# Dilated-attention layer: banded natural-group logits, a third PSUM bank for probability transposes, and merged value matmuls in attend

A Trainium2 kernel in raw Bass, reviewed for correctness before it was run.

## The reference

~~~python
import math
import jax, jax.numpy as jnp
from jax import lax
import numpy as np
D_MODEL = 1024
BATCH = 1
SEQ = 512
DEPTH = 2
N_MIXERS = 2
EXPAND = 2
D_INNER = EXPAND * D_MODEL
EPS = 1e-6
HG_DK = 128
HG_HEADS = D_INNER // HG_DK
HG_DV = D_INNER // HG_HEADS
HG_CHUNK = 32
ATT_HEAD_DIM = 128
ATT_HEADS = D_INNER // ATT_HEAD_DIM
DILATED_GROUPS = ((128, 1), (512, 4), (2048, 16))
N_GROUPS = len(DILATED_GROUPS)
ATT_BLOCK = 128
N_BUCKETS = 32
MAX_DISTANCE = 2048
N_A = (DEPTH + 1) // 2
N_B = DEPTH // 2
ATT_IN_COLS = (3 * N_GROUPS + 1) * D_INNER
HG_IN_COLS = 4 * D_INNER
kernel_name = "hgrn2_dilated_swa_interleaved_hybrid"
def rmsnorm(x, g):
    xf = x.astype(jnp.float32)
    y = xf * lax.rsqrt(jnp.mean(xf * xf, axis=-1, keepdims=True) + EPS)
    return (y * g.astype(jnp.float32)).astype(x.dtype)
def proj_cols(u, w, start, width):
    return u @ w[:, start:start + width]
def hgrn2_mixer(u, w_in, lb, norm_g, w_out):
    B, S, _ = u.shape
    W = D_INNER
    q = proj_cols(u, w_in, 0, W)
    f_pre = proj_cols(u, w_in, W, W)
    i_in = proj_cols(u, w_in, 2 * W, W)
    gate = proj_cols(u, w_in, 3 * W, W)
    f = lb + (1.0 - lb) * jax.nn.sigmoid(f_pre.astype(jnp.float32))
    log_f = jnp.log(f)
    k = 1.0 - f
    n_chunks = S // HG_CHUNK
    def chunks(t):
        t = t.astype(jnp.float32).reshape(B, n_chunks, HG_CHUNK, HG_HEADS, -1)
        return t.transpose(1, 0, 3, 2, 4)
    causal = jnp.tril(jnp.ones((HG_CHUNK, HG_CHUNK), dtype=bool))
    def step(state, xs):
        q_c, k_c, lf_c, v_c = xs
        b = jnp.cumsum(lf_c, axis=2)
        b_last = b[:, :, -1:, :]
        q_dec = q_c * jnp.exp(b)
        scores = jnp.einsum('bhcd,bhsd->bhcs', q_dec, k_c * jnp.exp(-b))
        scores = jnp.where(causal, scores, 0.0)
        o = (jnp.einsum('bhcs,bhse->bhce', scores, v_c)
             + jnp.einsum('bhcd,bhde->bhce', q_dec, state))
        state = (jnp.exp(b_last[:, :, 0, :])[..., None] * state
                 + jnp.einsum('bhcd,bhce->bhde', k_c * jnp.exp(b_last - b), v_c))
        return state, o
    s0 = jnp.zeros((B, HG_HEADS, HG_DK, HG_DV), jnp.float32)
    _, o = lax.scan(step, s0, (chunks(q), chunks(k), chunks(log_f), chunks(i_in)))
    o = o.transpose(1, 0, 3, 2, 4).reshape(B, S, HG_HEADS, HG_DV)
    o = o * lax.rsqrt(jnp.mean(o * o, axis=-1, keepdims=True) + EPS)
    o = o.reshape(B, S, D_INNER) * norm_g.astype(jnp.float32)
    y = o * jax.nn.silu(gate.astype(jnp.float32))
    return y.astype(u.dtype) @ w_out
def t5_bucket(dist):
    max_exact = N_BUCKETS // 2
    df = jnp.maximum(dist, 1).astype(jnp.float32)
    large = max_exact + (jnp.log(df / max_exact) / math.log(MAX_DISTANCE / max_exact)
                         * (N_BUCKETS - max_exact)).astype(jnp.int32)
    large = jnp.minimum(large, N_BUCKETS - 1)
    return jnp.where(dist < max_exact, dist, large)
def dilated_group(q, k, v, bias_table, window, dilation):
    B, S, H, E = q.shape
    d = dilation
    L = S // d
    n_blk = -(-L // ATT_BLOCK)
    Lp = n_blk * ATT_BLOCK
    sub_window = window // d
    def by_residue(t):
        t = t.reshape(B, L, d, H, E).transpose(0, 2, 1, 3, 4)
        return jnp.pad(t, ((0, 0), (0, 0), (0, Lp - L), (0, 0), (0, 0)))
    def banded(t):
        t = jnp.pad(t, ((0, 0), (0, 0), (ATT_BLOCK, 0), (0, 0), (0, 0)))
        t = t.reshape(B, d, n_blk + 1, ATT_BLOCK, H, E)
        return jnp.concatenate([t[:, :, :-1], t[:, :, 1:]], axis=3)
    qb = by_residue(q).reshape(B, d, n_blk, ATT_BLOCK, H, E)
    kb = banded(by_residue(k))
    vb = banded(by_residue(v))
    a = jnp.arange(ATT_BLOCK)[:, None]
    c = jnp.arange(2 * ATT_BLOCK)[None, :]
    rel = ATT_BLOCK + a - c
    band = (rel >= 0) & (rel <= sub_window)
    kpos = (jnp.arange(n_blk)[:, None, None] - 1) * ATT_BLOCK + c[None]
    mask = band[None] & (kpos >= 0)
    bucket = t5_bucket(jnp.maximum(rel, 0) * d)
    bias = bias_table[bucket].astype(jnp.float32).transpose(2, 0, 1)
    s = jnp.einsum('brnqhe,brnkhe->brnhqk', qb, kb,
                   preferred_element_type=jnp.float32) * (E ** -0.5) + bias
    s = jnp.where(mask[None, None, :, None], s, -1e30)
    m = jnp.max(s, axis=-1, keepdims=True)
    p = jnp.exp(s - m)
    den = jnp.sum(p, axis=-1)
    o = jnp.einsum('brnhqk,brnkhe->brnqhe', p, vb.astype(jnp.float32))
    o = o / den.transpose(0, 1, 2, 4, 3)[..., None]
    lse = (m[..., 0] + jnp.log(den)).transpose(0, 1, 2, 4, 3)
    o = o.reshape(B, d, Lp, H, E)[:, :, :L].transpose(0, 2, 1, 3, 4).reshape(B, S, H, E)
    lse = lse.reshape(B, d, Lp, H)[:, :, :L].transpose(0, 2, 1, 3).reshape(B, S, H)
    return o, lse
def dilated_attention_mixer(u, w_in, rel_bias, w_out):
    B, S, _ = u.shape
    W = D_INNER
    outs, lses = [], []
    for g, (window, dilation) in enumerate(DILATED_GROUPS):
        base = 3 * g * W
        q = proj_cols(u, w_in, base, W).reshape(B, S, ATT_HEADS, ATT_HEAD_DIM)
        k = proj_cols(u, w_in, base + W, W).reshape(B, S, ATT_HEADS, ATT_HEAD_DIM)
        v = proj_cols(u, w_in, base + 2 * W, W).reshape(B, S, ATT_HEADS, ATT_HEAD_DIM)
        table = rel_bias[:, g * ATT_HEADS:(g + 1) * ATT_HEADS]
        o, lse = dilated_group(q, k, v, table, window, dilation)
        outs.append(o)
        lses.append(lse)
    wts = jax.nn.softmax(jnp.stack(lses, axis=0), axis=0)
    o = jnp.einsum('gbsh,gbshe->bshe', wts, jnp.stack(outs, axis=0)).reshape(B, S, W)
    gate = proj_cols(u, w_in, 3 * N_GROUPS * W, W)
    y = o * jax.nn.silu(gate.astype(jnp.float32))
    return y.astype(u.dtype) @ w_out
def setup_inputs(seed: int = 0) -> dict:
    key = jax.random.key(seed)
    ks = jax.random.split(key, 10)
    f32 = jnp.float32
    x = jax.random.normal(ks[0], (BATCH, SEQ, D_MODEL), f32)
    ln_g = 1.0 + 0.02 * jax.random.normal(ks[1], (DEPTH, D_MODEL), f32)
    hg_w_in = jax.random.normal(ks[2], (N_A, D_MODEL, HG_IN_COLS), f32) * D_MODEL ** -0.5
    hg_lb_logits = 0.1 * jax.random.normal(ks[3], (DEPTH + 1, D_INNER), f32)
    hg_norm_g = 1.0 + 0.02 * jax.random.normal(ks[4], (N_A, D_INNER), f32)
    hg_w_out = jax.random.normal(ks[5], (N_A, D_INNER, D_MODEL), f32) * D_INNER ** -0.5
    att_w_in = jax.random.normal(ks[6], (N_B, D_MODEL, ATT_IN_COLS), f32) * D_MODEL ** -0.5
    att_w_out = jax.random.normal(ks[7], (N_B, D_INNER, D_MODEL), f32) * D_INNER ** -0.5
    rel_bias = 0.2 * jax.random.normal(ks[8], (N_BUCKETS, N_GROUPS * ATT_HEADS), f32)
    final_g = 1.0 + 0.02 * jax.random.normal(ks[9], (D_MODEL,), f32)
    return {"x": x, "ln_g": ln_g, "hg_w_in": hg_w_in, "hg_lb_logits": hg_lb_logits,
            "hg_norm_g": hg_norm_g, "hg_w_out": hg_w_out, "att_w_in": att_w_in,
            "att_w_out": att_w_out, "rel_bias": rel_bias, "final_g": final_g}
def reference(x, ln_g, hg_w_in, hg_lb_logits, hg_norm_g, hg_w_out, att_w_in, att_w_out,
              rel_bias, final_g):
    lower_bounds = jnp.cumsum(jax.nn.softmax(hg_lb_logits.astype(jnp.float32), axis=0), axis=0)
    h = x
    for i in range(DEPTH):
        u = rmsnorm(h, ln_g[i])
        j = i // N_MIXERS
        if i % N_MIXERS == 0:
            y = hgrn2_mixer(u, hg_w_in[j], lower_bounds[i], hg_norm_g[j], hg_w_out[j])
        else:
            y = dilated_attention_mixer(u, att_w_in[j], rel_bias, att_w_out[j])
        h = h + y.astype(h.dtype)
    return rmsnorm(h, final_g)
_drawn_inputs = setup_inputs
def setup_inputs(seed=0):
    import zlib
    import numpy as np
    out = dict(_drawn_inputs(seed))
    spreads = {}
    factors = {}
    for name, (base, spread) in spreads.items():
        noise = np.random.default_rng([zlib.crc32(name.encode()), seed]).standard_normal(out[name].shape)
        drawn = base * np.exp(spread * noise) if base else spread * noise
        out[name] = __import__('jax').numpy.asarray(drawn.astype(out[name].dtype))
    for name, factor in factors.items():
        out[name] = (out[name] * factor).astype(out[name].dtype)
    return out
~~~

## The kernel before

This version passed the check below.

Parts that the change does not touch are left out, as marked.

~~~python
from contextlib import ExitStack
import numpy as np
import concourse.bass as bass
from concourse import mybir
F32 = mybir.dt.float32
F32R = mybir.dt.float32r
ALU = mybir.AluOpType
ACT = mybir.ActivationFunctionType
AX = mybir.AxisListType
ds = bass.ds
P = 128
S = 512
D = 1024
W = 2048
KT = D // P
H = W // P
HQ = 4
NQ = H // HQ
ST = S // P
CH = 32
NC = P // CH
GROUPS = 3
RES = 4
BUCKETS = 32
EPS = 1e-6
QSCALE = float(P) ** -0.5
MASKED = -1e30
LN_MAX = 2.0 ** 63
SLOTS = 4
TW = 1024
BANKS = 3
EXT = 384
# ... lines 33 to 65 left out
HG = Layer(0, 0, 0, 3, 1)
AT = Layer(HG.tiles, HG.events, 3 * NQ * HG.groups, 7, GROUPS)
HG_COLS = (1 * W, 0 * W, 3 * W)
AT_COLS = (0, W, 3 * W, 4 * W, 6 * W, 7 * W, 9 * W)
HG_VALUE = (2 * W,)
AT_VALUE = (2 * W, 5 * W, 8 * W)
F_, Q_, G_ = 0, 1, 2
Q0, K0, Q1, K1, Q2, K2, GA = range(7)
LINKS_HG = 4 * 5
LINKS_AT = 4 * 8
CLASSES = 4
MEM = P // CLASSES
PAIR = P + MEM
TILES = [(0, 0)] + [(b, c) for b in range(1, ST) for c in (b - 1, b)] + [(r, g) for g in (1, 2) for r in range(RES)]
NATURAL = 2 * ST - 1
TURNED = NATURAL + RES
BATCHES = [range(i, min(i + 4, TURNED)) for i in range(0, TURNED, 4)]
def program(nc, x, ln_g, hg_w_in, hg_lb, hg_norm, hg_w_out, at_w_in, at_w_out, rel_bias, final_g,
            consts, classes, onehot, relmask, out):
    ctx = ExitStack()
    with ctx:
        def sb(name, shape, dt=F32):
            return ctx.enter_context(nc.sbuf_tensor(name, shape, dt))
        def sem(name):
            return ctx.enter_context(nc.semaphore(name))
# ... lines 91 to 94 left out
        ext_dram = nc.dram_tensor("ext_rows", [GROUPS, H, EXT], F32, kind="Internal").ap()
        bias_dram = nc.dram_tensor("bias_tiles", [H, P, 4 * P], F32, kind="Internal").ap()
        nat_dram = nc.dram_tensor("natural_stats", [2, S], F32, kind="Internal").ap()
        res_dram = nc.dram_tensor("residue_stats", [2, S], F32, kind="Internal").ap()
        ident = sb("ident", [P, P])
        causal = sb("causal", [P, P])
        restart = sb("restart", [P, S])
# ... lines 102 to 106 left out
        eps = sb("eps", [P, 1])
        u = {"hi": sb("u_hi", [P, KT, S], F32R), "lo": sb("u_lo", [P, KT, S], F32R)}
        hT = sb("hT", [P, KT, S])
        raw = sb("raw", [P, SLOTS, TW])
        w = {"hi": sb("w_hi", [P, SLOTS, TW], F32R), "lo": sb("w_lo", [P, SLOTS, TW], F32R)}
        y = {"hi": sb("y_hi", [P, HQ, S], F32R), "lo": sb("y_lo", [P, HQ, S], F32R)}
        v_sb = [sb(f"v{g}", [P, ST, S]) for g in range(GROUPS)]
        y_f = sb("y_f", [P, S])
        eg = sb("eg", [P, S])
        sg = sb("sg", [P, S])
        tmp = sb("tmp", [P, 2, S])
        osq_hi, osq_lo = sb("osq_hi", [P, S], F32R), sb("osq_lo", [P, S], F32R)
        osq = {"hi": osq_hi[:, :], "lo": osq_lo[:, :]}
        rstd = sb("rstd", [P, S])
        rows = sb("rows", [P, 10, S])
        ef, fg, kk, lnf, bb, eb, enb, kend, spare_row, sT = [rows[:, i, :] for i in range(10)]
        sq_sum = rows[:, 0, :]
        qx = sb("qx", [P, ST, NC + 1, NC, CH])
        aft = sb("aft", [P, S])
        tail = sb("tail", [P, ST, NC + 1])
        undo = sb("undo", [P, ST, NC])
        kT = sb("kT", [P, ST - 1, P])
        state = sb("state", [P, ST - 1, P])
        qk = sb("qk", [P, 6, S])
        flat_rows = rows[:, :, :].rearrange("p a b -> p (a b)")
        pT = flat_rows[:, 0:len(TILES) * P].rearrange("p (a b) -> p a b", b=P)
        probs = flat_rows[:, 4 * S:8 * S].rearrange("p (a b) -> p a b", b=2 * P)
        bias_n = sb("bias_n", [P, 2 * P])
        bias_r = sb("bias_r", [P, PAIR])
        same_class = sb("same_class", [P, CLASSES])
        staged_v = rows[:, 8:10, :]
        stat = sb("stat", [P, 2, 2, ST])
        stat_o = sb("stat_o", [P, 2, 2, ST])
        negm = sb("negm", [P, 2 * ST])
        both = sb("both", [P, 2, 2, ST])
        merge = sb("merge", [P, 2, 2, ST])
        share = sb("share", [P, 2, ST])
        cols = sb("cols", [P, 16])
        nat = [v_sb[1 + t // 2][:, 2 * (t % 2):2 * (t % 2) + 2, :] for t in range(ST)]
        spare = [qk[:, 0:2, :], qk[:, 2:4, :], qk[:, 4:6, :], rows[:, 8:10, :]]
        prow = probs[:, :, :].rearrange("p a b -> p (a b)")
        onehot_sb = pT[:, :, :].rearrange("p a b -> p (a b)")[0:BUCKETS, 0:GROUPS * EXT]
        qx_flat = qx[:, :, :, :, :].rearrange("p a r j c -> p (a r j c)")
        relmask_sb = qx_flat[0:H, 0:GROUPS * EXT]
        ext_sb = qx_flat[0:H, GROUPS * EXT:2 * GROUPS * EXT]
        def q_steps(b, r, j, n):
            at = ((b * (NC + 1) + r) * NC + j) * CH
            return bass.AP(qx_flat.tensor, qx_flat.offset + at, [list(qx_flat.ap[0]), [(NC + 1) * CH, n], [1, CH]])
        relb_sb = bias_n[0:BUCKETS, 0:GROUPS * H]
        fg_bc = v_sb[0][:, 0:2, :].rearrange("p a b -> p (a b)")
        proj = [ctx.enter_context(nc.psum_tensor(f"proj{i}", [P, S], F32)) for i in range(BANKS)]
        inner = [ctx.enter_context(nc.psum_tensor(f"inner{i}", [P, S], F32)) for i in range(5)]
        p_sc, p_kT, p_U, p_O, p_ss = inner
        p_S = inner[0:2]
        p_T = (inner[2], inner[4])
        x_loaded = [sem(f"x_loaded{i}") for i in range(ST)]
        const_loaded = [sem(f"const_loaded{i}") for i in range(9)]
        loaded = [sem(f"loaded{i}") for i in range(SLOTS)]
        bank_free = [sem(f"bank_free{i}") for i in range(BANKS)]
        def sems(names):
            return [sem(n) for n in names.split()]
        ones_ready, ones_r_ready, eps_ready, x_T, x_copied = sems("ones_ready ones_r_ready eps_ready x_T x_copied")
        x_squared, x_rstd_step, x_rstd, diag_ready, rstd_spread = sems("x_squared x_rstd_step x_rstd diag_ready rstd_spread")
        param_T, param_ready, lb_step, lb_exp = sems("param_T param_ready lb_step lb_exp")
        ext_done, ext_ready, ext_stored, bias_stored = sems("ext_done ext_ready ext_stored bias_stored")
        sp_met, pool_met = sems("sp_met pool_met")
        hi_ready, w_ready, value_tile_done, proj_done = sems("hi_ready w_ready value_tile_done proj_done")
        raw_hi_ready, raw_ready = sems("raw_hi_ready raw_ready")
        sq_ready, sq_added, feature_sums = sems("sq_ready sq_added feature_sums")
        rcol_step, rcol_ready, rstd_step = sems("rcol_step rcol_ready rstd_step")
        rstd_ready, u_made, u_hi_ready, u_ready = sems("rstd_ready u_made u_hi_ready u_ready")
        link_hg, link_at = sems("link_hg link_at")
        sigf_bounded, sigf_step, sigf_ready = sems("sigf_bounded sigf_step sigf_ready")
        sigma_bounded, sigma_step, sigma_ready = sems("sigma_bounded sigma_step sigma_ready")
        f_ready, lnf_ready, b_ready, eb_ready = sems("f_ready lnf_ready b_ready eb_ready")
        q_ready, keys_ready, scores_done, sT_ready = sems("q_ready keys_ready scores_done sT_ready")
        kend_ready = sem("kend_ready")
        kT_done, kT_ready, U_done, state_ready = sems("kT_done kT_ready U_done state_ready")
        squared, osq_hi_ready, osq_ready = sems("squared osq_hi_ready osq_ready")
        osum_done, orstd_step, orstd_ready = sems("osum_done orstd_step orstd_ready")
        O_done, y_made, y_hi_ready, y_ready = sems("O_done y_made y_hi_ready y_ready")
        nat_done, res_done, nat_logits = sems("nat_done res_done nat_logits")
        res_logits, nat_probs, res_probs, bias_used = sems("res_logits nat_probs res_probs bias_used")
        stat_a, stat_b, merge_in, merge_exp = sems("stat_a stat_b merge_in merge_exp")
        scaled, T_done, T_even, T_odd = sems("scaled T_done T_even T_odd")
        spread_out = sem("spread_out")
        v_moved = [sem(f"v_moved{i}") for i in range(2)]
# ... lines 194 to 198 left out
        def quads(eng, body):
            with eng.Fori(0, NQ - 1) as q:
                body(q, False)
            body(NQ - 1, True)
        def wait_turn(eng, met, signal, value):
            eng.wait_ge(signal, value)
# ... lines 205 to 221 left out
        def value_bank(layer, q, e):
            first = 0 if q is None else layer.heads
            if layer is AT and q is None and e < ST:
                return inner[e]
            if layer is AT and q is None and e == 2 * ST - 1:
                return inner[ST]
            if (layer is AT or q is None) and e == first + ST - 1:
                return inner[0]
            return proj[layer.event(q, e)[1]]
        def final_bank(t, half):
            return inner[t] if half == 0 else inner[ST] if t == 0 else proj[t - 1]
        FIRST_HALVES = ST * KT // 2
        def second_half(t):
# ... lines 235 to 237 left out
        def _(sp):
# ... lines 239 to 248 left out
            def load_after(layer, q, n, last):
                number, slot, _ = layer.tile(q, n)
                ahead = n + SLOTS
                if q is None:
                    where = (None, "value", ahead // 4, ahead % 4) if ahead < layer.pro else \
                        (0, *layer.kind(ahead - layer.pro, False))
                elif ahead < layer.quad_tiles(last):
                    what = layer.kind(ahead, last)
                    where = (q + 1 if what[0] == "value" else q, *what)
                elif not last:
                    where = (q + 1, *layer.kind(ahead - layer.T, False))
                elif layer is HG:
                    where, layer = (None, "value", 0, ahead - layer.quad_tiles(last)), AT
                else:
# ... lines 263 to 267 left out
            load_x(0)
            sp.dma_start(ident[:, :], consts[:, 0:P]).then_inc(const_loaded[0], 16)
            for t in range(1, ST):
                load_x(t)
# ... lines 272 to 282 left out
            for layer in (HG, AT):
                for n in range(layer.pro):
                    load_after(layer, None, n, False)
                if layer is HG:
                    sp.wait_ge(ext_ready, GROUPS)
# ... lines 288 to 341 left out
        def _(pe):
# ... lines 343 to 348 left out
            def head_tile(layer, q, n, half):
                number, slot, _ = layer.tile(q, n)
# ... lines 351 to 359 left out
            def values(layer, q, group, s, half):
# ... lines 361 to 365 left out
                for i in range(2 * half, 2 * half + 2):
                    number, slot, _ = layer.tile(q, first + i)
# ... lines 368 to 379 left out
            def value_step(layer, group, k, s):
                number, slot, _ = layer.tile(None, 4 * group + k // 2)
# ... lines 382 to 401 left out
            def feature_sum():
                pe.wait_ge(sq_added, KT - 1)
                nc.tensor.matmul(p_ss[:, :], ones[:, :], sq_sum[:, :], start=True, stop=True).then_inc(feature_sums, 1)
            def bias_rows():
                pe.wait_ge(const_loaded[5], 16)
                pe.wait_ge(const_loaded[7], 16)
                for g in range(GROUPS):
                    nc.tensor.matmul(inner[1 + g][0:H, 0:EXT], relb_sb[:, g * H:(g + 1) * H],
                                     onehot_sb[:, g * EXT:(g + 1) * EXT], start=True, stop=True).then_inc(ext_done, 1)
            def out_column(layer, q, tile, event, c, heads):
                number, slot, _ = layer.tile(q, tile)
# ... lines 413 to 415 left out
                for k in heads:
                    if c == 0:
                        pe.wait_ge(y_ready, (0 if layer is HG else H) + head(q, k) + 1)
                    at = (2 * k + c % 2) * P
                    ins = split_matmuls(proj[bank], lambda a: w[a][:, slot, at:at + P],
                                        lambda b: y[b][:, k, :], k == heads[0], k == heads[-1])
                ins.then_inc(proj_done, 1)
# ... lines 423 to 430 left out
            def final_transpose(t, k):
                nc.tensor.transpose(final_bank(t, k // 4)[:, (k % 4) * P:(k % 4 + 1) * P],
                                    hT[:, k, t * P:(t + 1) * P], ident[:, :]).then_inc(fin_T, 1)
            def out_projection(layer, q, last):
                tile = layer.heads + (0 if last else layer.pro)
# ... lines 436 to 444 left out
            for i in range(ST * KT):
# ... lines 446 to 448 left out
                if i >= 16 and i % 4 == 0:
                    pe.wait_ge(x_copied, i // 4 - 3)
                nc.tensor.transpose(inner[(i // 4) % 4][:, (i % 4) * P:(i % 4 + 1) * P],
                                    nat[t][:, k // 4, (k % 4) * P:(k % 4 + 1) * P], ident[:, :]).then_inc(x_T, 1)
            for i in (1, 2, 3):
                pe.wait_ge(const_loaded[i], 16)
            nc.tensor.transpose(proj[0][:, 0:80], prow[0:80, 0:P], ident[0:80, 0:80]).then_inc(param_T, 1)
            pe.wait_ge(diag_ready, 1)
            nc.tensor.matmul(p_ss[:, :], ones[:, :], y_f[:, :], start=True, stop=True).then_inc(rstd_spread, 1)
            pe.wait_ge(param_ready, 1)
            for k in range(KT):
# ... lines 460 to 464 left out
            def scores(g):
                pe.wait_ge(keys_ready, g + 1)
                for b in range(ST):
                    for c in range(NC):
                        own = slice(c * CH, (c + 1) * CH)
                        to = p_sc[own, b * P + c * CH:(b + 1) * P].rearrange("p (j c) -> p j c", c=CH)
                        ins = nc.tensor.matmul(to, aft[:, b * P + c * CH:b * P + (c + 1) * CH],
                                               q_steps(b, 0, c, NC - c), start=True, stop=True)
                ins.then_inc(scores_done, 1)
                pe.wait_ge(kend_ready, g + 1)
                for b in range(ST - 1):
                    ins = nc.tensor.transpose(p_kT[:, b * P:(b + 1) * P], kend[:, b * P:(b + 1) * P], ident[:, :])
                ins.then_inc(kT_done, 1)
            def updates(g, h):
                pe.wait_ge(kT_ready, g + 1)
                for b in range(ST - 1):
                    ins = nc.tensor.matmul(p_U[:, b * P:(b + 1) * P], kT[:, b, :], v_sb[0][:, b, h * P:(h + 1) * P],
                                           start=True, stop=True)
                ins.then_inc(U_done, 1)
            def outputs(g, h):
# ... lines 485 to 487 left out
                for b in range(ST):
                    s = slice(b * P, (b + 1) * P)
                    ins = nc.tensor.matmul(p_O[:, s], v_sb[0][:, b, h * P:(h + 1) * P], sT[:, s],
                                           start=True, stop=(b == 0))
                    if b:
                        ins = nc.tensor.matmul(p_O[:, s].rearrange("p (j c) -> p j c", c=CH), state[:, b - 1, :],
                                               q_steps(b, 1, 0, NC), start=False, stop=True)
                ins.then_inc(O_done, 1)
            def norm_sum(g):
                pe.wait_ge(osq_ready, g + 1)
                nc.tensor.matmul(p_ss[:, :], ones_r[:, :], osq["hi"], start=True, stop=False)
                nc.tensor.matmul(p_ss[:, :], ones_r[:, :], osq["lo"], start=False, stop=True).then_inc(osum_done, 1)
            def recurrence(g, h, half):
                if half == 0:
                    scores(g)
                elif half == 1:
                    updates(g, h)
                elif half == 2:
                    outputs(g, h)
                elif half == 3:
                    norm_sum(g)
            def hg_body(q, last):
                for h in range(HQ):
                    for half in range(2 * HG.per_head):
                        head_tile(HG, q, HG.per_head * h + half // 2, half % 2)
                        if h:
                            recurrence(head(q, h - 1), h - 1, half)
                for half in range(KT):
                    if last:
                        out_column(HG, q, HG.heads + half // 2, HG.heads + half, half, range(HQ - 1))
                    else:
                        values(HG, q, 0, half // 2, half % 2)
                    recurrence(head(q, HQ - 1), HQ - 1, half)
                out_projection(HG, q, last)
            quads(pe, hg_body)
            for k in range(KT):
                if k == KT - 1:
                    feature_sum()
                for s in range(ST):
                    if k or s >= 2:
                        value_step(AT, 0, k, s)
            for k in range(KT):
                for s in range(ST):
                    value_step(AT, 1, k, s)
            for s in range(ST):
                for half in range(2):
                    values(AT, None, 2, s, half)
            def natural_logits(q, h):
                wait_emptied(pe, AT, q, 7 * h + K0)
                for b in range(ST):
                    lo = max(b - 1, 0) * P
                    n = (b + 1) * P - lo
                    bank = p_S[b // 2]
                    at = (b % 2) * 2 * P
                    ins = nc.tensor.matmul(bank[:, at:at + n], qk[:, 0, b * P:(b + 1) * P], qk[:, 1, lo:lo + n],
                                           start=True, stop=True)
                    if b % 2:
                        ins.then_inc(nat_done, 1)
            def residue_logits(g, q, h):
                wait_emptied(pe, AT, q, 7 * h + K2)
                pe.wait_ge(nat_logits, g + 1)
                for r in range(RES):
                    for c in range(CLASSES):
                        own, s = slice(c * MEM, (c + 1) * MEM), slice(r * P + c * MEM, r * P + (c + 1) * MEM)
                        at = ((r % 2) * 2 + 1) * P
                        nc.tensor.matmul(p_S[r // 2][own, at:at + MEM], qk[:, 4, s], qk[:, 5, s], start=True, stop=True)
                for r in range(RES):
                    s = slice(r * P, (r + 1) * P)
                    at = (r % 2) * 2 * P
                    ins = nc.tensor.matmul(p_S[r // 2][:, at:at + P], qk[:, 2, s], qk[:, 3, s], start=True, stop=True)
                    if r % 2:
                        ins.then_inc(res_done, 1)
            def transposes(g, batches):
                for n in batches:
                    if n < 2:
                        pe.wait_ge(scaled, 2 * g + n + 1)
                    if n == 2:
                        pe.wait_ge(T_even, 2 * g + 1)
                    for i in BATCHES[n]:
                        b, c = TILES[i]
                        if i < NATURAL:
                            src = probs[:, b, (c - b + 1 if b else 0) * P:(c - b + 2 if b else 1) * P]
                        else:
                            src = probs[:, ST + b, 0:P]
                        ins = nc.tensor.transpose(p_T[n % 2][:, (i % 4) * P:(i % 4 + 1) * P], src, ident[:, :])
                    ins.then_inc(T_done, 1)
            def attend(g, h):
                pe.wait_ge(T_even, 2 * g + 2)
                pe.wait_ge(T_odd, g + 1)
                pe.wait_ge(spread_out, g + 1)
                if h == 0:
                    for moved in v_moved:
                        pe.wait_ge(moved, (g // HQ + 1) * 2 * 16 * CLASSES)
                by_class = p_O[:, :].rearrange("p (m c r) -> p r c m", c=CLASSES, r=RES)
                for i, (b, c) in enumerate(TILES):
                    if i < NATURAL:
                        vals, o = v_sb[0][:, c, h * P:(h + 1) * P], p_O[:, b * P:(b + 1) * P]
                    else:
                        vals, o = v_sb[c][:, b, h * P:(h + 1) * P], by_class[:, b]
                    ins = nc.tensor.matmul(o, vals, pT[:, i, :], start=(i == 0), stop=(i == len(TILES) - 1),
                                           skip_group_check=True)
                ins.then_inc(O_done, 1)
            def attention(g, h, half):
                if half == 3:
                    transposes(g, (0, 1))
                elif half == 4:
                    transposes(g, (2,))
                elif half == 5:
                    attend(g, h)
            def at_body(q, last):
                for h in range(HQ):
                    for half in range(2 * AT.per_head):
                        head_tile(AT, q, AT.per_head * h + half // 2, half % 2)
                        if h:
                            attention(head(q, h - 1), h - 1, half - 1)
                        if half == 2 * K1:
                            natural_logits(q, h)
                        elif half == 2 * GA:
                            residue_logits(head(q, h), q, h)
                for half in range(KT if last else 2 * AT.pro):
                    if last:
                        out_column(AT, q, AT.heads + half // 2, AT.heads + half, half, range(HQ - 1))
                        attention(head(q, HQ - 1), HQ - 1, half - 1)
                    else:
                        if half == 2 * (ST - 1):
                            pe.wait_ge(res_logits, head(q, HQ - 1) + 1)
                        values(AT, q, half // 8, half // 2 % 4, half % 2)
                        attention(head(q, HQ - 1), HQ - 1, half - 1)
                out_projection(AT, q, last)
            quads(pe, at_body)
            final_transposes(KT - 2)
            final_transposes(KT - 1)
        @block.scalar
        def _(act):
            def split_hi(layer, q, n, last):
                number, slot, use = layer.tile(q, n)
                if layer is AT and last and n + SLOTS >= layer.quad_tiles(True):
                    return
                act.wait_ge(loaded[slot], use * 16 + 32)
                wait_tile_done(act, layer, q, n, last)
                nc.scalar.activation(w["hi"][:, slot, :], raw[:, slot, :], ACT.Copy).then_inc(hi_ready, 1)
            def copy_values(layer, q, group, e):
# ... lines 630 to 634 left out
                if layer is AT and group == 2:
                    move_values(q, e, s, bank)
                    return
                nc.scalar.activation(v_sb[group][:, s, :], value_bank(layer, q, e)[:, :], ACT.Copy,
                                     scale=cols[:, 8 + ST * group + s:9 + ST * group + s] if raw_u else 1.0)\
                    .then_inc(bank_free[bank], 1)
# ... lines 641 to 645 left out
            def u_high(which, k):
                if which:
                    wait_tile_done(act, AT, None, 4 + k // 2, False)
                act.wait_ge(u_made, which * KT + k + 1)
                nc.scalar.activation(u["hi"][:, k, :], tmp[:, k % 2, :], ACT.Copy).then_inc(u_hi_ready, 1)
# ... lines 651 to 679 left out
            def first_value_events(layer):
                for i in range(3):
                    split_hi(layer, None, i, False)
                for s in range(ST):
                    copy_values(layer, None, 0, s)
                split_hi(layer, None, 3, False)
            def raw_value_events():
                for i in range(ST):
# ... lines 688 to 691 left out
                    u_high(1, 2 * i + 1)
                    split_hi(AT, None, 4 + i, False)
                    if i == 0:
                        act.wait_ge(rcol_ready, 1)
# ... lines 696 to 698 left out
            def value_events(layer, q, group, first):
                base = 4 * group + (0 if q is None else layer.heads)
                for s in range(first, ST):
                    if s == ST - 1:
                        for i in range(3):
                            split_hi(layer, q, base + i, False)
                    copy_values(layer, q, group, base + s)
                split_hi(layer, q, base + 3, False)
            act.wait_ge(ones_ready, 1)
            nc.scalar.activation(ones_r[:, :], ones[:, :], ACT.Copy).then_inc(ones_r_ready, 1)
# ... lines 709 to 713 left out
            def square(g):
                act.wait_ge(O_done, g + 1)
                nc.scalar.activation(enb[:, :], p_O[:, :], ACT.Square).then_inc(squared, 1)
                act.wait_ge(squared, g + 1)
                nc.scalar.activation(osq["hi"], enb[:, :], ACT.Copy).then_inc(osq_hi_ready, 1)
# ... lines 719 to 800 left out
            def store_natural(g):
                act.wait_ge(nat_probs, 4 * g + 4)
                act.dma_start(natural[0], stat[:, 0, :, :].rearrange("p k b -> p (k b)"),
                              allow_slow_non_contiguous=True).then_inc(stat_a, 16)
            def load_natural(g):
                act.wait_ge(stat_a, 48 * g + 16)
# ... lines 807 to 812 left out
            def load_residue(g):
                act.wait_ge(stat_b, 48 * g + 32)
                act.dma_start(stat_o[:, 0, :, :].rearrange("p k b -> p (k b)"), natural[1],
                              allow_slow_non_contiguous=True).then_inc(stat_b, 16)
            def merge_exps(g):
                act.wait_ge(merge_in, g + 1)
                nc.scalar.activation(merge[:, :, :, :], both[:, :, :, :], ACT.Exp).then_inc(merge_exp, 1)
            def copy_odd(g):
                act.wait_ge(T_done, 3 * g + 2)
                nc.scalar.activation(pT[:, BATCHES[1][0]:BATCHES[1][-1] + 1, :],
                                     p_T[1][:, :].rearrange("p (a b) -> p a b", b=P), ACT.Copy).then_inc(T_odd, 1)
            def at_body(q, last):
                for h in range(HQ):
# ... lines 826 to 899 left out
        def _(dve):
            def split_lo(layer, q, n, last):
                if layer is AT and last and n + SLOTS >= layer.quad_tiles(True):
                    return
                number, slot, _ = layer.tile(q, n)
# ... lines 905 to 940 left out
            for i in range(2 * ST):
# ... lines 942 to 949 left out
                nc.vector.tensor_copy(hT[:, 4 * half:4 * half + 4, t * P:(t + 1) * P],
                                      inner[i % 4][:, :].rearrange("p (a b) -> p a b", b=P)).then_inc(x_copied, 1)
            dve.wait_ge(param_T, 1)
            nc.vector.tensor_copy(param[:, :], proj[0][:, 0:80]).then_inc(param_ready, 1)
# ... lines 954 to 1024 left out
            def decays(link, q, h, g, low_before):
                number, bank, _ = HG.event(q, 3 * h + Q_)
                chunk = lambda t: t[:, :].rearrange("p (b j c) -> p b j c", b=ST, j=NC)
                A = chunk(eb)[:, :, :, CH - 1:CH]
# ... lines 1029 to 1055 left out
            def osq_low(g):
                dve.wait_ge(osq_hi_ready, g + 1)
                nc.vector.tensor_tensor(osq["lo"], enb[:, :], osq["hi"].bitcast(F32), ALU.subtract).then_inc(osq_ready, 1)
            def hg_output(link, g):
                dve.wait_ge(orstd_ready, g + 1)
# ... lines 1061 to 1078 left out
            def last_shares(q):
# ... lines 1080 to 1102 left out
                add_squares(4)
                split_lo(HG, q, HG.heads + 3, True)
                raw_low(7)
                add_squares(5)
# ... lines 1107 to 1164 left out
            for n in range(3):
                split_lo(AT, None, n, False)
            dve.wait_ge(rstd_ready, 2)
            picked = (y_f, eg)
            for i, row in enumerate((rstd[:, :].rearrange("p (t n) -> p t n", t=ST),
                                     rstd[:, :].rearrange("p (n r) -> p r n", r=RES))):
                nc.vector.tensor_tensor(picked[i][:, :].rearrange("p (t n) -> p t n", t=ST), row,
                                        ident[:, :].unsqueeze(1).broadcast_to([P, ST, P]), ALU.mult).then_inc(rcol_step, 1)
            for i in range(2):
                dve.wait_ge(rcol_step, i + 1)
                ins = nc.vector.tensor_reduce(cols[:, 8 + ST * i:8 + ST * (i + 1)],
                                              picked[i][:, :].rearrange("p (t n) -> p t n", t=ST), AX.X, ALU.add)
            ins.then_inc(rcol_ready, 1)
            split_lo(AT, None, 3, False)
            norm(1)
            for n in range(8, AT.pro):
                split_lo(AT, None, n, False)
            def biases(g, first, tile, done, loaded_, banks, signal, link):
                dve.wait_ge(loaded_, 16 * g + 16)
# ... lines 1184 to 1202 left out
            def merge_and_scale(link, g):
                dve.wait_ge(stat_a, 48 * g + 48)
                dve.wait_ge(stat_b, 48 * g + 48)
                link(nc.vector.tensor_tensor(share[:, :, :], stat[:, :, 0, :], stat_o[:, :, 0, :], ALU.max))
                nc.vector.tensor_tensor(both[:, 0, :, :], stat[:, :, 0, :], share[:, :, :], ALU.subtract)
                nc.vector.tensor_tensor(both[:, 1, :, :], stat_o[:, :, 0, :], share[:, :, :], ALU.subtract)\
                    .then_inc(merge_in, 1)
                dve.wait_ge(merge_exp, g + 1)
                nc.vector.tensor_tensor(both[:, 0, :, :], merge[:, 0, :, :], stat[:, :, 1, :], ALU.mult)
                link(nc.vector.tensor_tensor(both[:, 1, :, :], merge[:, 1, :, :], stat_o[:, :, 1, :], ALU.mult))
                link(nc.vector.tensor_tensor(share[:, :, :], both[:, 0, :, :], both[:, 1, :, :], ALU.add))
                link(nc.vector.reciprocal(share[:, :, :], share[:, :, :]))
                link(nc.vector.tensor_tensor(share[:, :, :], share[:, :, :], merge[:, 0, :, :], ALU.mult))
                for i in range(2 * ST):
                    n = P if i == 0 else 2 * P if i < ST else PAIR
                    ins = nc.vector.tensor_scalar(probs[:, i, 0:n], probs[:, i, 0:n],
                                                  share[:, i // ST, i % ST:i % ST + 1], None, ALU.mult)
                    if i % ST == ST - 1:
                        ins.then_inc(scaled, 1)
            def spread_classes(link, g):
                dve.wait_ge(scaled, 2 * g + 2)
                within = probs[:, ST:2 * ST, PAIR:PAIR + MEM]
                link(nc.vector.transpose(within, probs[:, ST:2 * ST, P:PAIR]))
                nc.vector.tensor_tensor(pT[:, TURNED:TURNED + RES, :].rearrange("p r (c m) -> p r c m", c=CLASSES),
                                        within.unsqueeze(2).broadcast_to([P, RES, CLASSES, MEM]),
                                        same_class[:, :].unsqueeze(1).unsqueeze(3).broadcast_to([P, RES, CLASSES, MEM]),
                                        ALU.mult).then_inc(spread_out, 1)
            def copy_even(g, b):
                dve.wait_ge(T_done, 3 * g + b + 1)
                nc.vector.tensor_copy(pT[:, BATCHES[b][0]:BATCHES[b][-1] + 1, :],
                                      p_T[0][:, 0:len(BATCHES[b]) * P].rearrange("p (a b) -> p a b", b=P))\
                    .then_inc(T_even, 1)
            def at_output(g):
                dve.wait_ge(O_done, H + g + 1)
                nc.vector.tensor_tensor(y_f[:, :], p_O[:, :], sg[:, :], ALU.mult).then_inc(y_made, 1)
            def at_body(q, last):
                links = 0
                def link(ins):
                    nonlocal links
                    links += 1
                    ins.then_inc(link_at, 1)
                    dve.wait_ge(link_at, q * LINKS_AT + links)
                for h in range(HQ):
                    g, before = head(q, h), head(q, h - 1) if h else None
                    for i in range(7):
                        if i == K1 and h:
                            at_output(before)
                            y_low(before + H, h - 1)
                        if i == K1:
                            biases(g, 0, bias_n[:, :], nat_done, bias_loaded[0], p_S, nat_logits, link)
                        if i == GA:
                            biases(g, ST, bias_r[:, :], res_done, bias_loaded[1], p_S, res_logits, link)
                        if i == K0 and h:
                            merge_and_scale(link, before)
                        gate_first = last and h == HQ - 1
                        if i == GA and gate_first:
                            bound_gate(H + g)
                            gate(AT, q, h, H + g, 7 * h + GA)
                        split_lo(AT, q, 7 * h + i, last)
                        if i == GA and not gate_first:
                            bound_gate(H + g)
# ... lines 1264 to 1310 left out
def shape_constants():
    consts = np.zeros((P, 2 * P + S), np.float32)
    consts[:, 0:P] = np.eye(P)
    consts[:, P:2 * P] = np.triu(np.ones((P, P)))
    consts[:, 2 * P:] = (np.arange(S) % CH != 0)
    onehot = np.zeros((BUCKETS, GROUPS, EXT), np.float32)
    relmask = np.full((H, GROUPS, EXT), MASKED, np.float32)
    for g, (window, dilation) in enumerate(((128, 1), (512, 4), (2048, 16))):
        order = (1, RES, RES * CLASSES)[g]
        for e in range(EXT):
# ... lines 1321 to 1327 left out
def kernel(**inputs):
    import concourse.bacc as bacc
    from concourse.bass_utils import run_bass_kernel_spmd
    nc = bacc.Bacc("TRN2", target_bir_lowering=False, num_devices=1)
    consts, classes, onehot, relmask = shape_constants()
    a = {n: np.ascontiguousarray(v) for n, v in inputs.items()}
# ... lines 1334 to 1339 left out
    args = [nc.dram_tensor(n, v.shape, F32, kind="ExternalInput").ap() for n, v in arrays.items()]
    out = nc.dram_tensor("out", (S, D), F32, kind="ExternalOutput").ap()
# ... lines 1342 to 1345 left out
~~~

## The change

The change cuts TensorE work and stalls in the attention layer. In blocks 1 to 3 of the natural group, each 32-query chunk computes only the 160 keys its band can reach, and the masked bias covers the rest. The third batch of probability transposes gets its own PSUM bank, `inner[0]`, so all three batches issue back to back without waiting for the first batch to be copied out. In `attend`, each natural value block is multiplied once against the two probability tiles that share it, instead of once per tile.

~~~diff
--- before.py
+++ after.py
@@ -157,9 +157,9 @@
         proj = [ctx.enter_context(nc.psum_tensor(f"proj{i}", [P, S], F32)) for i in range(BANKS)]
         inner = [ctx.enter_context(nc.psum_tensor(f"inner{i}", [P, S], F32)) for i in range(5)]
         p_sc, p_kT, p_U, p_O, p_ss = inner
         p_S = inner[0:2]
-        p_T = (inner[2], inner[4])
+        p_T = (inner[2], inner[4], inner[0])
         x_loaded = [sem(f"x_loaded{i}") for i in range(ST)]
         const_loaded = [sem(f"const_loaded{i}") for i in range(9)]
         loaded = [sem(f"loaded{i}") for i in range(SLOTS)]
         bank_free = [sem(f"bank_free{i}") for i in range(BANKS)]
@@ -538,10 +538,15 @@
                     lo = max(b - 1, 0) * P
                     n = (b + 1) * P - lo
                     bank = p_S[b // 2]
                     at = (b % 2) * 2 * P
-                    ins = nc.tensor.matmul(bank[:, at:at + n], qk[:, 0, b * P:(b + 1) * P], qk[:, 1, lo:lo + n],
-                                           start=True, stop=True)
+                    if b == 0:
+                        ins = nc.tensor.matmul(bank[:, at:at + n], qk[:, 0, 0:P], qk[:, 1, 0:P], start=True, stop=True)
+                    for j in range(NC if b else 0):
+                        own, seen = slice(j * CH, (j + 1) * CH), P + CH
+                        ins = nc.tensor.matmul(bank[own, at + j * CH:at + j * CH + seen],
+                                               qk[:, 0, b * P + j * CH:b * P + (j + 1) * CH],
+                                               qk[:, 1, lo + j * CH:lo + j * CH + seen], start=True, stop=True)
                     if b % 2:
                         ins.then_inc(nat_done, 1)
             def residue_logits(g, q, h):
                 wait_emptied(pe, AT, q, 7 * h + K2)
@@ -560,17 +565,15 @@
             def transposes(g, batches):
                 for n in batches:
                     if n < 2:
                         pe.wait_ge(scaled, 2 * g + n + 1)
-                    if n == 2:
-                        pe.wait_ge(T_even, 2 * g + 1)
                     for i in BATCHES[n]:
                         b, c = TILES[i]
                         if i < NATURAL:
                             src = probs[:, b, (c - b + 1 if b else 0) * P:(c - b + 2 if b else 1) * P]
                         else:
                             src = probs[:, ST + b, 0:P]
-                        ins = nc.tensor.transpose(p_T[n % 2][:, (i % 4) * P:(i % 4 + 1) * P], src, ident[:, :])
+                        ins = nc.tensor.transpose(p_T[n][:, (i % 4) * P:(i % 4 + 1) * P], src, ident[:, :])
                     ins.then_inc(T_done, 1)
             def attend(g, h):
                 pe.wait_ge(T_even, 2 * g + 2)
                 pe.wait_ge(T_odd, g + 1)
@@ -578,21 +581,21 @@
                 if h == 0:
                     for moved in v_moved:
                         pe.wait_ge(moved, (g // HQ + 1) * 2 * 16 * CLASSES)
                 by_class = p_O[:, :].rearrange("p (m c r) -> p r c m", c=CLASSES, r=RES)
-                for i, (b, c) in enumerate(TILES):
-                    if i < NATURAL:
-                        vals, o = v_sb[0][:, c, h * P:(h + 1) * P], p_O[:, b * P:(b + 1) * P]
-                    else:
-                        vals, o = v_sb[c][:, b, h * P:(h + 1) * P], by_class[:, b]
-                    ins = nc.tensor.matmul(o, vals, pT[:, i, :], start=(i == 0), stop=(i == len(TILES) - 1),
-                                           skip_group_check=True)
+                for c in range(ST):
+                    n = 2 if c < ST - 1 else 1
+                    nc.tensor.matmul(p_O[:, c * P:(c + n) * P].rearrange("p (a b) -> p a b", b=P),
+                                     v_sb[0][:, c, h * P:(h + 1) * P], pT[:, 2 * c:2 * c + n, :],
+                                     start=(c == 0), stop=False, skip_group_check=True)
+                for i in range(NATURAL, len(TILES)):
+                    r, c = TILES[i]
+                    ins = nc.tensor.matmul(by_class[:, r], v_sb[c][:, r, h * P:(h + 1) * P], pT[:, i, :], start=False,
+                                           stop=(i == len(TILES) - 1), skip_group_check=True)
                 ins.then_inc(O_done, 1)
             def attention(g, h, half):
                 if half == 3:
-                    transposes(g, (0, 1))
-                elif half == 4:
-                    transposes(g, (2,))
+                    transposes(g, (0, 1, 2))
                 elif half == 5:
                     attend(g, h)
             def at_body(q, last):
                 for h in range(HQ):
@@ -1229,9 +1232,9 @@
                                         ALU.mult).then_inc(spread_out, 1)
             def copy_even(g, b):
                 dve.wait_ge(T_done, 3 * g + b + 1)
                 nc.vector.tensor_copy(pT[:, BATCHES[b][0]:BATCHES[b][-1] + 1, :],
-                                      p_T[0][:, 0:len(BATCHES[b]) * P].rearrange("p (a b) -> p a b", b=P))\
+                                      p_T[b][:, 0:len(BATCHES[b]) * P].rearrange("p (a b) -> p a b", b=P))\
                     .then_inc(T_even, 1)
             def at_output(g):
                 dve.wait_ge(O_done, H + g + 1)
                 nc.vector.tensor_tensor(y_f[:, :], p_O[:, :], sg[:, :], ALU.mult).then_inc(y_made, 1)
~~~

## The check

The check is the build for the chip, then a run in the instruction-level simulator with its race detector on. The run must end, and the outputs must be finite and agree with the reference within bounds. The ways it can end:

A. it passes
B. a data race: two accesses to the same memory (SBUF, PSUM or DRAM) that nothing orders, a PSUM bank conflict among them
C. a semaphore race: a wait that different increments can meet, or an increment or clear that is not ordered with a wait and can change what the wait sees
D. deadlock or hang: instructions wait on each other for ever, whether the build finds the cycle, the simulator stops, or the run times out
E. NaN or inf turns up in an output or on the way
F. wrong values: finite, but they differ from the reference by more than the check allows
G. a read of memory that was never written or still holds another tile's data, or an access out of bounds
H. the build refuses the kernel: no space, an operand or instruction that the hardware rules do not allow, or a check of the builder such as low-precision accumulation
I. the chip stops the program with an error

## The review, before the run

**Banded logits.** For query `a` the band is `a <= c <= a + 128`. Chunk `j` therefore needs keys `32j` to `32j + 159`, which is `seen = P + CH` = 160 columns. The largest end is 96 + 160 = 256, inside the 256-column half of the bank. Output partitions start at 0/32/64/96, as `residue_logits` already does.

Columns outside the band keep older PSUM data. Both `p_S` banks were filled in full by the x transposes and by the AT prologue's `inner[e]` values. The leftovers are finite and of moderate size, and the bias there is -1e30, so their exponentials are zero.

**Merged attend.** `TILES[2c]` is (c,c) and `TILES[2c+1]` is (c+1,c). Output columns `c*P:(c+n)*P` match them, and n = 1 at c = 3. The start at c = 0 clears the bank's written bits. Later matmuls add on the 128 columns already written and overwrite the new ones. The Trainium skill's "PSUM — Partial Sum Buffer" gives this rule. The residue tiles then add everywhere. Safe.

**Transpose counts.** T_done still rises by three per head. `copy_even(g, 0)` waits 3g+1, `copy_odd` waits 3g+2 and `copy_even(g, 2)` waits 3g+3. The bank index `p_T[b]` is right for b = 0 and 2. Batch 2 holds tiles 8–10 and needs `scaled` 2g+2, which n = 1 has already awaited.

**`inner[0]`, which is now `p_T[2]`.** It also serves as `p_S[0]` and as a value bank.
- Against residue biases of head g: `scaled` follows the `res_logits` chain through ACT and the stat DMAs, so the transposes come after that DVE read. Safe.
- Against `natural_logits` of the next head in the quad: at half 6, `attend(g-1)` runs first and waits `T_even, 2 * g + 2`. Safe.
- Against the final transposes: they follow the last attend. Safe.
- Against the value projection at the end of a non-last quad: `value_bank` returns `inner[0]` for AT at `e == first + ST - 1`, which is group 0, s = 3. This is the doubtful place.

The PE order after the heads, for q = 0 and g = 3, is:
- half 4: values s = 2 first half, then `attention(3, 3, 3)`. It waits `scaled` 7 and 8 and issues batches 0, 1 and 2. Batch 2 goes into `inner[0]` columns 0–383, and T_done reaches 12.
- half 5: values s = 2 second half; `attention` does nothing.
- half 6: `pe.wait_ge(res_logits, head(q, HQ - 1) + 1)`, which is 4 and long since met. Then values s = 3 first half writes all of `inner[0]`. Only after that does `attend` wait T_even 8.

DVE reads `inner[0]` in `copy_even(3, 2)` once T_done is 12, and its T_even increment to 8 signals that the read is over. PE waits for that value after the value matmuls, not before.

The unchanged `res_logits` wait guards only the older use of this bank, the residue logits. In the old code batch 2 used `inner[2]`, so that wait was enough.

Other waits that could order the pair:
- Weight tiles for s = 3 are the four already used by s = 0 at halves 0 and 1, so no fresh `w_ready` is needed.
- A `bank_free` wait on event heads+0 would need ACT to overwrite `v_sb[0]` before `attend` reads it, or would deadlock the old version. Placing this event in `inner[0]` exists to avoid that wait.
- `copy_odd` on ACT concerns `p_T[1]` only.

The only cover left would be in the omitted head of `values`, and the old kernel had no reason to wait for T_even there. So a PE write and a DVE read of `inner[0]` are unordered at the end of each non-last quad. About half a value event of matmuls lies between them, so the numbers may come out right by timing. A race detector should still report it.

**Least trust:** the half-6 value write against `copy_even(g, 2)`.

A 0.11, B 0.80, C 0.01, D 0.02, E 0.01, F 0.03, G 0.01, H 0.01, I 0.00

Forecast: B

## The result

The version failed with a data race.

~~~text
PsumBankConflict: PSUM bank conflict (core 0): DVE READ(inner0) and the earlier PE WRITE(inner0) both use PSUM bank 3, partitions 0-31, and nothing orders them: the earlier instruction is PE instruction #3705 and engine DVE is only synchronized with PE instructions through #3686. Two engines may not access one 2048-byte PSUM bank within the same 32-partition quadrant at the same time, reads included and whether or not their bytes overlap (here partitions 0-127 on PE and 0-127 on DVE): the bank is one single-ported RAM per partition and the hardware does not arbitrate. On trn2 the NEFF runs to completion and NRT reports TRAINIUM_NC_ERROR_TYPE_PSUM_COLLISION (NRT_EXEC_COMPLETED_WITH_ERR, code 1004), a colliding read can return corrupted data and a colliding Activation or DVE write is mostly dropped; measured for every pairing of a PE write, an Activation read or write and a DVE read or write in one block, clean across quadrants and across banks. Order the two with a semaphore wait, or put them on different banks. (neuron-cc's scheduler fences such pairs, in a pass concourse does not run; Tile serializes the accesses to each PSUM bank.)
Prior Instruction I-4116 :  PE Matmult out=[dt.float32@inner0_set:[[512, 128], [1, 512]]] in=[dt.float32r@w_hi_set+1024:[[4096, 128], [1, 512]], dt.float32r@u_hi_set+1408:[[4096, 128], [1, 128]]] start_tensor_calc=False stop_tensor_calc=False tile_size=(128, 128) tile_position=(0, 0) 
Current Instruction I-8678 : DVE TensorCopy wait:S[T_done]>=R[DVE_tmp_8675] out=[dt.float32@rows_set+1024:[[5120, 128], [1, 384]]] in=[dt.float32@inner0_set:[[512, 128], [1, 384]]]  update:S[T_even]++1
~~~

## The repair

A later version passed the same check. Against the failing version:

~~~diff
--- before.py
+++ after.py
@@ -152,19 +152,19 @@
         def q_steps(b, r, j, n):
             at = ((b * (NC + 1) + r) * NC + j) * CH
             return bass.AP(qx_flat.tensor, qx_flat.offset + at, [list(qx_flat.ap[0]), [(NC + 1) * CH, n], [1, CH]])
         relb_sb = bias_n[0:BUCKETS, 0:GROUPS * H]
         fg_bc = v_sb[0][:, 0:2, :].rearrange("p a b -> p (a b)")
         proj = [ctx.enter_context(nc.psum_tensor(f"proj{i}", [P, S], F32)) for i in range(BANKS)]
         inner = [ctx.enter_context(nc.psum_tensor(f"inner{i}", [P, S], F32)) for i in range(5)]
         p_sc, p_kT, p_U, p_O, p_ss = inner
         p_S = inner[0:2]
-        p_T = (inner[2], inner[4], inner[0])
+        p_T = (inner[2], inner[4], inner[1])
         x_loaded = [sem(f"x_loaded{i}") for i in range(ST)]
         const_loaded = [sem(f"const_loaded{i}") for i in range(9)]
         loaded = [sem(f"loaded{i}") for i in range(SLOTS)]
         bank_free = [sem(f"bank_free{i}") for i in range(BANKS)]
         def sems(names):
             return [sem(n) for n in names.split()]
         ones_ready, ones_r_ready, eps_ready, x_T, x_copied = sems("ones_ready ones_r_ready eps_ready x_T x_copied")
         x_squared, x_rstd_step, x_rstd, diag_ready, rstd_spread = sems("x_squared x_rstd_step x_rstd diag_ready rstd_spread")
         param_T, param_ready, lb_step, lb_exp = sems("param_T param_ready lb_step lb_exp")
~~~

## Why

**The fault.** The change makes `inner[0]` the third transpose bank: `p_T = (inner[2], inner[4], inner[0])`. That bank already had another use at the end of every quad but the last. In `value_bank`, the test `e == first + ST - 1` returns `inner[0]` for the fourth value event (s = 3) of group 0.

PE order in the tail of `at_body`, for the quad's last head g, is:
- Loop half 4 runs `values` for s = 2, first half, then `attention(..., half - 1)` with 3. This issues `transposes(g, (0, 1, 2))`, and batch 2 (tiles 8 to 10) fills columns 0 to 383 of `inner[0]`.
- Loop half 5 runs `values` for s = 2, second half.
- Loop half 6 waits `res_logits`, then runs `values` for s = 3, first half, into `inner[0]`. Only afterwards does `attend` wait `T_even, 2 * g + 2`.

On DVE, `copy_even(g, 2)` waits `T_done` at 3g+3 and reads 384 columns of `p_T[2]`. Its `T_even` increment signals that this read is over, and PE waits for it after the value matmuls. The `res_logits` wait covers the residue-bias read of the same bank, which comes earlier, and not this copy.

**The message.** The DVE instruction is a TensorCopy waiting on `T_done`, reading 384 columns of `inner0_set` and incrementing `T_even`, which is `copy_even(g, 2)`. The PE instruction reads `u_hi_set+1408`. Since 1408 = 2·512 + 384, that is k = 2, s = 3, a first-half matmul of the fourth value event.

The numbers fit as well. Take `split_matmuls` as three matmuls per k (its body is omitted) and one instruction number per matmul. If #3686 is the last transpose of batch 2, half 5 adds 12 and k = 0, 1 of half 6 add 6. The first matmul for k = 2 is then #3705, as reported.

Because this matmul is called earlier and has `start_tensor_calc=False`, the event's start matmul had already gone into the bank. The message therefore points to transposed probabilities overwritten before they were copied, not only to a missing proof of order.

**The repair.** One entry changes: `p_T = (inner[2], inner[4], inner[1])`. No value event inside an AT quad uses `inner[1]` by the printed `value_bank`, provided the omitted `event` returns a `proj` index, as `proj[layer.event(q, e)[1]]` requires.

Except after the very last head, its next PE writer is `natural_logits` through `p_S[1]`. Within a quad, that comes at half `2 * K1` = 6, after `attention(..., 5)` has run `attend` for the previous head and waited for `T_even`. Across quads, `attend` in the tail also precedes it. After the very last head the next writer shown is a final transpose (`final_bank` gives `inner[1]` for t = 1), and the printed calls come after the last `attend`.

In the other direction, batch 2 follows DVE's residue-bias read of `inner[1]` through `scaled`. This is a cure: the two uses now lie on different banks, and the remaining reuse of `inner[1]` is ordered by existing waits.

Everything else in the failing change stays: the banded logits, the merged value matmuls in `attend`, three transpose batches in a row, and the removed `T_even, 2 * g + 1` wait. The repaired version passed with all of them, so they are not the cause. Putting that wait back alone would not help: 2g+1 stands for the copy of batch 0, not batch 2 (not run).

Another possible cure, if nothing that DVE does before that copy waits on those matmuls (its order there is omitted), is to wait `T_even` at 2g+2 before the half-6 value matmuls (not run).

**Not settled.** The message does not name the quad. Whether the final values would have exceeded the bounds is not shown, since the run stopped at the conflict.

## On a chip

Yes, it can do harm: by the Trainium skill's "PSUM — Partial Sum Buffer", a TensorE write and a VectorE read in one bank and quadrant at once raise `PSUM_COLLISION`, the run ends with status 1004 and the read can return wrong data. Even without an exact overlap in time, the code lets the value matmuls replace the transposed probabilities before the copy, so `attend` would multiply by wrong tiles with no error raised. No chip run is shown.

## The review in hindsight

The review named the letter, the bank and the pair of instructions. The deciding step was to list every use of `inner[0]`, reach `value_bank`, and write the quad's tail out half by half. That showed "PE waits for that value after the value matmuls, not before", and that the `res_logits` wait belonged to an older use of the bank. The message's k = 2, s = 3 matmul falls in the half-6 value event the review singled out.

One remark is weak. The review said "so the numbers may come out right by timing". It allowed, without counting DVE's work, that the copy might come before the value matmuls. The message puts the PE write first, past the event's start matmul, so the bank was probably already overwritten in this run. The forecast did not depend on that remark.

## What to carry to other kernels

When a change moves data into a PSUM bank that already exists, list every user of that bank, including those that reach it through a helper function and only at the end of a loop trip. For each pair, find the wait that stands in front of the next writer in its program order; a wait for the right value placed after the write does not order that write. A wait that already guards the bank may cover only an older reader, so check which read each semaphore value stands for. If another bank's later writers already come behind such a wait, moving the data there can cure the conflict without a new semaphore; check as well that the moved write comes after that bank's earlier readers.
